# A change to a kernel

A Trainium2 kernel in Tile. Each change is traced through the code before it is run; then its result is given, and at the end why.

## The inputs

From the reference program:

~~~python
D_MODEL = 1024
BATCH = 1
SEQ = 1024
DEPTH = 2
CHUNK = 64
Q_BLOCK = 128
NORM_EPS = 1e-6
SB_HEADS = 8
SB_HEAD_DIM = 64
SB_WIDTH = SB_HEADS * SB_HEAD_DIM
POOL_WINDOWS = (2, 4, 8, 16)
POOL_GROUPS = len(POOL_WINDOWS)
POOL_WIDTH = D_MODEL - SB_WIDTH
POOL_GROUP_DIM = POOL_WIDTH // POOL_GROUPS
EVEN_IN_WIDTH = 3 * SB_WIDTH + POOL_WIDTH
EVEN_MIX_WIDTH = SB_WIDTH + POOL_WIDTH
GLA_HEADS = 4
GLA_KEY_WIDTH = D_MODEL // 2
GLA_VALUE_WIDTH = D_MODEL
GLA_KEY_DIM = GLA_KEY_WIDTH // GLA_HEADS
GLA_VALUE_DIM = GLA_VALUE_WIDTH // GLA_HEADS
GLA_GATE_RANK = 16
GLA_TAU = 16.0
ODD_IN_WIDTH = 2 * GLA_KEY_WIDTH + 2 * GLA_VALUE_WIDTH + GLA_GATE_RANK
FFN_HIDDEN = 2816
CONV_WIDTH = 3
N_EVEN = (DEPTH + 1) // 2
N_ODD = DEPTH // 2
kernel_name = "hybrid_stickbreak_pool_gla_convffn"
_drawn_inputs = setup_inputs
def setup_inputs(seed: int = 0) -> dict:
    key = jax.random.key(seed)
    ks = jax.random.split(key, 20)
    f32 = jnp.float32
    def nrm(k, shape, scale):
        return jax.random.normal(k, shape, f32) * scale
    return {
        "x": nrm(ks[0], (BATCH, SEQ, D_MODEL), 1.0),
        "mix_norm_even": 1.0 + nrm(ks[1], (N_EVEN, D_MODEL), 0.02),
        "w_in_even": nrm(ks[2], (N_EVEN, D_MODEL, EVEN_IN_WIDTH), D_MODEL ** -0.5),
        "sb_q_gain": 1.0 + nrm(ks[3], (N_EVEN, SB_HEAD_DIM), 0.02),
        "sb_k_gain": 1.0 + nrm(ks[4], (N_EVEN, SB_HEAD_DIM), 0.02),
        "pool_w": nrm(ks[5], (N_EVEN, POOL_GROUPS, POOL_GROUP_DIM, POOL_GROUP_DIM), POOL_GROUP_DIM ** -0.5),
        "pool_scale": 1.0 + nrm(ks[6], (N_EVEN, POOL_WIDTH), 0.1),
        "w_out_even": nrm(ks[7], (N_EVEN, EVEN_MIX_WIDTH, D_MODEL), EVEN_MIX_WIDTH ** -0.5),
        "mix_norm_odd": 1.0 + nrm(ks[8], (N_ODD, D_MODEL), 0.02),
        "w_in_odd": nrm(ks[9], (N_ODD, D_MODEL, ODD_IN_WIDTH), D_MODEL ** -0.5),
        "gla_w_a2": nrm(ks[10], (N_ODD, GLA_GATE_RANK, GLA_KEY_WIDTH), GLA_GATE_RANK ** -0.5),
        "gla_b_a": nrm(ks[11], (N_ODD, GLA_KEY_WIDTH), 0.01),
        "gla_o_gain": 1.0 + nrm(ks[12], (N_ODD, GLA_VALUE_DIM), 0.02),
        "w_out_odd": nrm(ks[13], (N_ODD, GLA_VALUE_WIDTH, D_MODEL), GLA_VALUE_WIDTH ** -0.5),
        "ffn_norm": 1.0 + nrm(ks[14], (DEPTH, D_MODEL), 0.02),
        "ffn_w_up": nrm(ks[15], (DEPTH, D_MODEL, 2 * FFN_HIDDEN), D_MODEL ** -0.5),
        "ffn_conv_w": nrm(ks[16], (DEPTH, CONV_WIDTH, 2 * FFN_HIDDEN), CONV_WIDTH ** -0.5),
        "ffn_conv_b": nrm(ks[17], (DEPTH, 2 * FFN_HIDDEN), 0.01),
        "ffn_w_down": nrm(ks[18], (DEPTH, FFN_HIDDEN, D_MODEL), FFN_HIDDEN ** -0.5),
    }
def setup_inputs(seed=0):
    import zlib
    import numpy as np
    out = dict(_drawn_inputs(seed))
    spreads = {}
    factors = {'mix_norm_even': 2.816,
     'sb_q_gain': 8.0,
     'sb_k_gain': 8.0,
     'mix_norm_odd': 3.473,
     'gla_b_a': 22.145,
     'gla_o_gain': 21.871,
     'ffn_norm': 2.878,
     'ffn_conv_b': 6.012}
    for name, (base, spread) in spreads.items():
        noise = np.random.default_rng([zlib.crc32(name.encode()), seed]).standard_normal(out[name].shape)
        drawn = base * np.exp(spread * noise) if base else spread * noise
        out[name] = __import__('jax').numpy.asarray(drawn.astype(out[name].dtype))
    for name, factor in factors.items():
        out[name] = (out[name] * factor).astype(out[name].dtype)
    return out
~~~

## The kernel

This version passes the check below. Parts that the changes do not touch are left out, as marked.

~~~python
import itertools
from contextlib import ExitStack
import numpy as np
import concourse.bass as bass
import concourse.tile as tile
from concourse import mybir
from concourse.masks import make_identity
from concourse._compat import with_exitstack
F32 = mybir.dt.float32
R32 = mybir.dt.float32r
AF = mybir.ActivationFunctionType
ALU = mybir.AluOpType
P = 128
T = 1024
D = 1024
KT = D // P
NT = T // P
EPS = 1e-6
MASK = 1e30
HEADS = 8
HD = 64
NPAIR = HEADS // 2
POOLG = 4
HALO = 16
GH = 4
GDK = 128
GDV = 256
RANK = 16
NCH = T // 64
TAU = 16.0
FH = 2816
FT = FH // P
FGROUP = 2
C_MIXE = 0
C_FFN0 = 8
C_MIXO = 16
C_FFN1 = 24
C_QG = 32
C_KG = 33
C_PS = 34
C_BA = 38
C_OG = 42
C_CONV = 44
NPAR = C_CONV + 2 * 4 * 2 * FT
# ... lines 45 to 67 left out
):
    nc = tc.nc
    V, S, G, PE = nc.vector, nc.scalar, nc.gpsimd, nc.tensor
    PSUM = bass.MemoryType.PSUM
    ctx.enter_context(tc.manual_schedule(engines={mybir.EngineType.PE}))
    const = ctx.enter_context(tc.tile_pool(name="const", bufs=1))
    wpool = ctx.enter_context(tc.tile_pool(name="wpool", bufs=2))
    hpool = ctx.enter_context(tc.tile_pool(name="hpool", bufs=16))
    small = ctx.enter_context(tc.tile_pool(name="small", bufs=2))
    xpool = ctx.enter_context(tc.tile_pool(name="xpool", bufs=11))
    psum = ctx.enter_context(tc.tile_pool(name="psum", bufs=1, space=PSUM))
    dram = ctx.enter_context(tc.tile_pool(name="dram", bufs=1, space=bass.MemoryType.DRAM))
    def slot(dtype, name):
        return xpool.tile([P, T], dtype, tag="x", name=name)
    turns = {}
    def share_out(**uses):
        turns.clear()
        turns.update({u: itertools.cycle(b) for u, b in uses.items()})
    def bank(tag):
        return psum.tile([P, 512], F32, tag=f"bank{next(turns[tag])}", name=tag)
    share_out(lin=(0, 1), z=(2, 3), t=(4, 5), d=(6, 7))
    HALVES = [slice(0, 512), slice(512, 1024)]
    ORDER = [0, 4, 1, 5, 2, 6, 3, 7]
    def load_split(src, pool=None, tags=("whi", "wlo", "wraw"), eng=None, nb=2, raw=None, parts=None):
        n = src.shape[1]
        pool = pool or wpool
        if raw is None:
            raw = (pool if len(tags) > 2 else wpool).tile([P, n], F32, tag=tags[2] if len(tags) > 2 else "wraw",
                                                      name="wraw", bufs=2 if "draw" in tags else 1)
        hi = pool.tile([P, n], R32, tag=tags[0], name="whi", bufs=nb)
        lo = pool.tile([P, n], R32, tag=tags[1], name="wlo", bufs=nb)
        def part(cs):
            nc.sync.dma_start(raw[:, cs], src[:, cs])
            S.copy(hi[:, cs], raw[:, cs])
            (eng or V).tensor_tensor(lo[:, cs], raw[:, cs], hi[:, cs].bitcast(F32), op=ALU.subtract)
        if parts is not None:
            parts.extend(lambda cs=cs: part(cs) for cs in HALVES)
        else:
            part(slice(0, n))
        return hi, lo
    def mm3(out, w, a, first, last):
        (wh, wl), (ah, al) = w, a
        n = len(out)
        for i in range(n):
            PE.matmul(out[i], wh, ah[i], start=first, stop=False)
        for i in range(n):
            PE.matmul(out[i], wh, al[i], start=False, stop=False)
        for i in range(n):
            PE.matmul(out[i], wl, ah[i], start=False, stop=last)
    def halves(t):
        return [t[:, cs] for cs in HALVES]
    def run(*gens):
        for g in gens:
            for _ in g:
                pass
    class Filler:
        def __init__(self):
            self.gens, self.debt = [], 0.0
        def add(self, *gens):
            self.gens += gens
        def fill(self, us):
            self.debt += us
            n = 0
            while n < len(self.gens) and self.debt > 0:
# ... lines 132 to 138 left out
                else:
                    self.debt -= c
            if not self.gens:
                self.debt = 0.0
        def drain(self, others=()):
            others = list(others)
            while self.gens:
                for c in self.gens.pop(0):
                    behind = [self.gens, others]
                    while c is None and any(behind):
                        q = behind[0] or behind[1]
                        try:
                            if next(q[0]) is not None:
                                break
                        except StopIteration:
# ... lines 154 to 160 left out
            self.gens, self.debt = [], 0.0
    def linear(src, h, evac, tag, ks=None, eng=None, late=None):
        w = load_split(src, eng=eng) if not isinstance(src, tuple) else src
        ks = ks or list(range(KT))
        ps = [bank(tag), bank(tag)]
        for n, k in enumerate(ks):
            sl = slice(k * P, (k + 1) * P)
            mm3(ps, (w[0][:, sl], w[1][:, sl]), (halves(h[k][0]), halves(h[k][1])),
                n == 0, n == len(ks) - 1)
            yield 1.3
        if late is not None:
            late.append(lambda: [evac(cs, p) for cs, p in zip(HALVES, ps)])
            return
        for cs, p in zip(HALVES, ps):
            evac(cs, p)
    def linear_h(src, h, evac, ks=None, eng=None, tag="lin"):
        w = load_split(src, eng=eng) if not isinstance(src, tuple) else src
        ks = ks or list(range(KT))
        for cs in HALVES:
            ps = bank(tag)
            for n, k in enumerate(ks):
                sl = slice(n * P, (n + 1) * P)
                mm3([ps], (w[0][:, sl], w[1][:, sl]), ([h[k][0][:, cs]], [h[k][1][:, cs]]),
                    n == 0, n == len(ks) - 1)
                yield 0.65
            evac(cs, ps)
    class Norm:
        def __init__(self, gain_col, acc_tile, sq_tile, add_eng=None):
            self.col, self.acc_tile, self.sq_tile = gain_col, acc_tile, sq_tile
            self.h, self.add_eng = [], add_eng
        def add(self, x, parts=None):
            k = len(self.h)
            hi = hpool.tile([P, T], R32, tag="h", name="h_hi")
            lo = hpool.tile([P, T], R32, tag="h", name="h_lo")
            g = pcol(self.col + k)
            for cs in parts or [slice(0, T)]:
                S.activation(hi[:, cs], x[:, cs], AF.Copy, scale=g)
                V.scalar_tensor_tensor(lo[:, cs], x[:, cs], g, hi[:, cs].bitcast(F32), op0=ALU.mult,
                                       op1=ALU.subtract)
            self.h.append((hi, lo))
            if k == 0:
# ... lines 202 to 205 left out
            S.activation(sq, x, AF.Square)
            (self.add_eng or (V if k == KT - 1 else G)).tensor_tensor(self.acc, self.acc, sq, op=ALU.add)
        def stats(self, tag):
            st = bank(tag)
            for j in range(NT):
                PE.matmul(st[:, 2 * j:2 * j + 2], self.acc[:, j * P:(j + 1) * P], ones[:, 0:2],
                          start=True, stop=True, skip_group_check=True)
            rt = small.tile([P, NT], F32, tag="rt", name="rt")
            S.activation(rt, st[:, 0:2 * NT].rearrange("p (j c) -> p j c", c=2)[:, :, 0],
                         AF.Sqrt, scale=1.0 / D, bias=epsc)
            V.reciprocal(rstd_tok, rt)
            self.dg = self.sq_tile()
            V.tensor_tensor(self.dg.rearrange("p (j m) -> p j m", m=P),
                            ident.unsqueeze(1).to_broadcast([P, NT, P]),
                            rstd_tok.unsqueeze(2).to_broadcast([P, NT, P]), op=ALU.mult)
        def spread(self, tags):
            for cs in HALVES:
                bc = bank(next(tags))
                PE.matmul(bc, ones, self.dg[:, cs], start=True, stop=True)
                S.copy(rstd_bc[:, cs], bc)
    class NormBlocks(Norm):
        def __init__(self, layer, gain_col, acc_tile, sq_tile):
            Norm.__init__(self, gain_col, acc_tile, sq_tile)
            self.layer, self.n = layer, 0
            self.b11, self.b12, self.b21, self.b22 = [], [], [], []
        def block(self, src, g=None):
            t = hpool.tile([P, T], R32, tag="h", name="blk")
            hi, lo = t[:, 0:512], t[:, 512:T]
            S.activation(hi, src, AF.Copy, scale=g)
            V.scalar_tensor_tensor(lo, src, g, hi.bitcast(F32), op0=ALU.mult, op1=ALU.subtract)
            return t
        def add(self, m, x):
            xs[m] = dram.tile([P, T], F32, tag=f"xs{self.layer}_{m}", name="xs")
            nc.sync.dma_start(xs[m], x)
            g = pcol(self.col + m)
            if m < KT // 2:
                self.b11.append(self.block(x[:, 0:512], g))
                self.b12.append(self.block(x[:, 512:T], g))
# ... lines 244 to 250 left out
            else:
                sq = self.sq_tile()
                S.activation(sq, x, AF.Square)
                V.tensor_tensor(self.acc, self.acc, sq, op=ALU.add)
            if m < KT // 2:
                S.activation(x, x, AF.Copy, scale=g)
    prm = const.tile([P, NPAR], F32, name="prm")
    nc.sync.dma_start(prm[:, 0:C_CONV], par[:, 0:C_CONV])
    cntc = const.tile([P, 4, 16], F32, name="cntc")
    ident = const.tile([P, P], F32, name="ident")
    make_identity(nc, ident)
    ones = const.tile([P, P], F32, name="ones")
    G.memset(ones, 1.0)
    epsc = const.tile([P, 1], F32, name="epsc")
    G.memset(epsc, EPS)
    ind2 = const.tile([P, 2], F32, name="ind2")
# ... lines 267 to 269 left out
    rstd_bc = const.tile([P, T], F32, name="rstd_bc")
    rstd_tok = const.tile([P, NT], F32, name="rstd_tok")
    nbig = const.tile([P, P], R32, name="nbig")
    later = const.tile([P, P], R32, name="later")
    def pcol(c):
        return prm[:, c:c + 1]
    ev = ExitStack()
    ep = ev.enter_context(tc.tile_pool(name="even", bufs=2, reuse_waits="tile"))
    def etile(tag, dtype=F32, n=T, bufs=2):
        return ep.tile([P, n], dtype, tag=tag, name=tag, bufs=bufs)
    tri = etile("pw", F32, 528)[:, 0:P]
    G.affine_select(out=tri, in_=ones, compare_op=ALU.is_ge, fill=0.0,
                    base=0, pattern=[[1, P]], channel_multiplier=-1)
    S.copy(later, tri)
    S.activation(nbig, ident, AF.Copy, scale=-MASK)
    norm = Norm(C_MIXE, lambda: slot(F32, "nacc"), lambda: etile("kl"), V)
    for k in range(KT):
        xt = slot(F32, "xt")
        if k == 0:
            pq, pk = [], []
            w_q0 = load_split(wqk[0], eng=G, parts=pq)
            w_k0 = load_split(wqk[NPAIR], eng=G, raw=etile("kg", F32, T, 1), parts=pk)
            for cs, p in zip(HALVES, (pq, pk)):
                nc.sync.dma_start(xt[:, cs], xT[0:P, cs])
                p[0]()
            pq[1]()
            pk[1]()
        else:
            nc.sync.dma_start(xt, xT[k * P:(k + 1) * P, :])
        norm.add(xt, HALVES if k == 0 else None)
    nc.sync.dma_start(prm[:, C_CONV:], par[:, C_CONV:])
    nc.sync.dma_start(cntc, cnt)
    h = norm.h
    vt = [None] * NPAIR
    def values(half):
        wt = [load_split(wv[half, c], ep if half == 0 else None, ("ath", "atl") if half == 0 else ("whi", "wlo"))
              for c in range(2)]
        for pp in range(2):
            vt[2 * half + pp] = [slot(R32, "vt") for _ in range(2)]
        for j in range(NT):
            ps = bank("lin")[:, 0:256]
            for k in range(KT):
                wh, wl = wt[k // 4]
                sl = slice((k % 4) * 256, (k % 4 + 1) * 256)
                ts_ = slice(j * P, (j + 1) * P)
                mm_h, mm_l = h[k][0][:, ts_], h[k][1][:, ts_]
                PE.matmul(ps, mm_h, wh[:, sl], start=k == 0, stop=False)
                PE.matmul(ps, mm_h, wl[:, sl], start=False, stop=False)
                PE.matmul(ps, mm_l, wh[:, sl], start=False, stop=k == KT - 1)
                yield 0.325
            rs = rstd_tok[:, j:j + 1]
            for pp in range(2):
                dst = vt[2 * half + pp][j // 4].rearrange("p (j h t d) -> p j h t d", j=4, h=2, t=2)[:, j % 4]
                src = ps[:, pp * P:(pp + 1) * P].rearrange("p (h d) -> p h d", h=2)
                S.activation(dst[:, :, 0, :], src, AF.Copy, scale=rs)
                V.scalar_tensor_tensor(dst[:, :, 1, :], src, rs, dst[:, :, 0, :].bitcast(F32),
                                       op0=ALU.mult, op1=ALU.subtract)
    rows = [(slice(64 * a, 64 * a + 64), slice(64 - 64 * a, 128 - 64 * a)) for a in range(2)]
    preps = {}
    W1, W2, W3, W4, W5 = 5, 4, 3, 3, 4
    def qk_prep(p, start=None):
        qg = slot(F32, "qg")
        sc = small.tile([P, 2, NT, 2], F32, tag="sc", name="sc")
        sqs = {}
        def square(i, cs, ps):
            sqs[i, cs.start] = sq = etile("sq", F32, 512, 2)
            S.activation(sq, ps, AF.Square)
        def stats(i):
            st = bank("t" if start is None else "d")
            for j in range(NT):
                sq = sqs[i, 512 * (j // 4)]
                PE.matmul(st[:, 2 * j:2 * j + 2], sq[:, (j % 4) * P:(j % 4 + 1) * P], ind2,
                          start=True, stop=True, skip_group_check=True)
            rb = rstd_tok.unsqueeze(2).to_broadcast([P, NT, 2])
            V.tensor_tensor(sc[:, i], st[:, 0:16].rearrange("p (j c) -> p j c", c=2), rb, op=ALU.mult)
            V.tensor_tensor(sc[:, i], sc[:, i], rb, op=ALU.mult)
        def q_evac(cs, ps):
            S.activation(qg[:, cs], ps, AF.Copy, scale=pcol(C_QG))
            square(0, cs, ps)
        kg = etile("kg", F32, T, 1)
        def k_evac(cs, ps):
            S.activation(kg[:, cs], ps, AF.Copy, scale=pcol(C_KG))
            square(1, cs, ps)
        if start is not None:
            yield from start(q_evac, k_evac)
            stats(0)
            yield 1.7
            yield None
        else:
            yield from linear_h(wqk[p], h, q_evac, eng=G)
            for _ in range(W1):
                yield None
            stats(0)
            yield 1.7
            yield from linear_h(wqk[NPAIR + p], h, k_evac, eng=G)
            for _ in range(W2):
                yield None
        stats(1)
        yield 1.7
        sf = sc.rearrange("p a j c -> p (a j c)")
        S.activation(sf, sf, AF.Sqrt, scale=1.0 / HD, bias=epsc)
        V.reciprocal(sf, sf)
        V.tensor_tensor(sc, sc, rstd_tok.unsqueeze(1).unsqueeze(3).to_broadcast([P, 2, NT, 2]), op=ALU.mult)
        qsc = small.tile([P, 2, NT * 2], F32, tag="qsc", name="qsc", bufs=3)
        V.tensor_scalar_mul(qsc[:, 0], sf[:, 0:16], HD ** -0.5)
        V.tensor_scalar_mul(qsc[:, 1], sf[:, 0:16], -(HD ** -0.5))
        yield None
        yield None
        rks = []
        for i in range(2):
            rk = etile("sq", F32, 512, 2)
            V.tensor_copy(rk.rearrange("p (j h d) -> p j h d", j=4, h=2),
                          sc[:, 1, 4 * i:4 * i + 4].unsqueeze(3).to_broadcast([P, 4, 2, HD]))
            rks.append(rk)
        for _ in range(W3):
            yield None
        for i, cs in enumerate(HALVES):
            bc = bank("t" if start is None else "d")
            for j in range(4):
                PE.transpose(bc[:, j * P:(j + 1) * P], rks[i][:, j * P:(j + 1) * P], ident)
            V.tensor_tensor(kg[:, cs], kg[:, cs], bc, op=ALU.mult)
        yield 1.7
        preps[p] = qg, kg, qsc
        if p == 0:
            stack(p, 0, (slice(0, 256), slice(256, T)), V)
        yield None
    heads = {}
    def stack(p, a, parts=(slice(0, T),), eng=G):
        qg, kg, qsc = preps[p]
        qs, kh, kl = etile("qs", R32), etile("kh", R32), etile("kl", R32)
        r, o = rows[a]
        for cs in parts:
            S.copy(kh[r, cs], kg[r, cs])
            S.copy(qs[r, cs], qg[r, cs])
            eng.tensor_tensor(kl[r, cs], kg[r, cs], kh[r, cs].bitcast(F32), op=ALU.subtract)
            eng.tensor_tensor(qs[o, cs], qg[r, cs], qs[r, cs].bitcast(F32), op=ALU.subtract)
            G.tensor_scalar(kh[o, cs], kh[r, cs].bitcast(F32), 1.0, 0.0, op0=ALU.mult, op1=ALU.add)
            G.tensor_scalar(kl[o, cs], kl[r, cs].bitcast(F32), 1.0, 0.0, op0=ALU.mult, op1=ALU.add)
        heads[p, a] = qs, kh, kl, qsc
    o_a = [None] * NPAIR
    o_b = [None] * POOLG
    o_d = {}
    SPILL = 2
    def pool_in(g):
        ob = o_b[g] = slot(F32, "o_b")
        yield from linear_h(wxb[g], h, lambda cs, ps: V.tensor_tensor(
            ob[:, cs], ps, rstd_bc[:, cs], op=ALU.mult), eng=G)
        w = 2 << g
        pooled = []
        for i in (1, 0):
            b0 = (512 - 16) * i
            n = 512 + 16 * i
            cur = ob[:, b0:b0 + n]
            for s in range(g + 1):
                d = 1 << s
                nx = etile("pw", F32, 528)
                if i == 0:
                    G.tensor_scalar(nx[:, 0:d], cur[:, 0:d], 1.0, 0.0, op0=ALU.mult, op1=ALU.add)
                    G.tensor_tensor(nx[:, d:n], cur[:, d:n], cur[:, 0:n - d], op=ALU.add)
                else:
                    G.tensor_tensor(nx[:, 2 * d:n], cur[:, 2 * d:n], cur[:, d:n - d], op=ALU.add)
                cur = nx
            if i == 0:
                G.tensor_tensor(cur[:, 0:16], cur[:, 0:16], cntc[:, g], op=ALU.mult)
            cs = HALVES[i]
            V.scalar_tensor_tensor(ob[:, cs], cur[:, n - 512:n], 1.0 / w, ob[:, cs],
                                   op0=ALU.mult, op1=ALU.subtract)
    def pool_out(g):
        ob = o_b[g]
        gh, gl = load_split(poolw[g], ep, ("gh", "gl"), nb=1)
        for cs in HALVES:
            ph, pl = etile("ph", R32, 512, 1), etile("pl", R32, 512, 1)
            S.copy(ph, ob[:, cs])
            V.tensor_sub(pl, ob[:, cs], ph.bitcast(F32))
            for _ in range(W4):
                yield None
            po = bank("t")
            mm3([po], (gh, gl), ([ph], [pl]), True, True)
            S.activation(ob[:, cs], po, AF.Copy, scale=pcol(C_PS + g))
            yield 0.65
        if g < SPILL:
            o_d[g] = dram.tile([P, T], F32, tag=f"ob{g}", name="ob")
            nc.sync.dma_start(o_d[g], ob)
    mix = [None] * KT
    x = [None] * KT
    first, last = [4, 5, 6, 0, 1, 2], [7, 3]
    def split_h(k):
        if k - NPAIR in o_d:
            return load_split(o_d[k - NPAIR], hpool, ("h", "h"), nb=16, eng=G)
        src = o_a[k] if k < NPAIR else o_b[k - NPAIR]
        mh = hpool.tile([P, T], R32, tag="h", name="mh")
        ml = hpool.tile([P, T], R32, tag="h", name="ml")
        S.copy(mh, src)
        (G if k == 6 else V).tensor_tensor(ml, src, mh.bitcast(F32), op=ALU.subtract)
        return mh, ml
    def out_first():
        for k in (4, 0, 5, 1, 6, 2):
            mix[k] = split_h(k)
            yield None
            yield None
        for m in range(KT - 1):
            if m == 2:
                yield from pool_out(POOLG - 1)
                mix[KT - 1] = split_h(KT - 1)
            yield from out_tile(m, load_split(woe[m]))
    def out_tile(m, w):
        x[m] = slot(F32, "x")
        nc.sync.dma_start(x[m], xT[m * P:(m + 1) * P, :])
        yield from linear_h(w, mix, lambda cs, ps: V.tensor_tensor(
            x[m][:, cs], x[m][:, cs], ps, op=ALU.add), ks=first)
    class Unit:
        pass
    units = []
    for p in range(NPAIR):
        for a in range(2):
            for g in range(NT // 2):
                grp = {"at": {}, "left": 0, "p": p, "a": a, "g": g}
                for iq in range(2):
                    above = None
                    for c in range((2 * g + iq) // 4, -1, -1):
                        u = Unit()
                        u.p, u.a, u.g, u.iq, u.c, u.grp, u.above = p, a, g, iq, c, grp, above
                        u.i = 2 * g + iq
                        u.k0, u.k1 = 512 * c, min((u.i + 1) * P, 512 * c + 512)
                        u.n = u.k1 - u.k0
                        grp["left"] += 1
                        units.append(u)
                        above = u
    def scores(u):
        qs, kh, kl, qsc = heads[u.p, u.a]
        n, first_ = u.n, u.above is None
        u.z = z = bank("z")[:, 0:n]
        lq = qs[:, u.i * P:(u.i + 1) * P]
        PE.matmul(z, lq, kh[:, u.k0:u.k1], start=True, stop=False)
        PE.matmul(z, lq, kl[:, u.k0:u.k1], start=False, stop=not first_)
        if first_:
            PE.matmul(z[:, n - P:n], nbig, later, start=False, stop=True)
        col = 2 * u.i + u.a
        u.pt = pt = etile("pt", F32, 513, 3)
        S.activation(pt[:, 0:n], z, AF.Sigmoid, scale=qsc[:, 1, col:col + 1])
        if first_:
            S.copy(pt[:, n:n + 1], ones[:, 0:1])
        S.activation(z, z, AF.Sigmoid, scale=qsc[:, 0, col:col + 1])
    def weights(u):
        n, pt, z, first_ = u.n, u.pt, u.z, u.above is None
        if not first_:
            V.tensor_copy(pt[:, n:n + 1], u.above.pt[:, 0:1])
        pr = pt[:, 0:n][:, ::-1]
        V.tensor_tensor_scan(pr, pr, z[:, ::-1], 1.0 if first_ else u.above.pt[:, 0:1],
                             op0=ALU.mult, op1=ALU.bypass)
        u.bt = etile("bt", F32, 512, 2)
        V.tensor_tensor(u.bt[:, 0:n], z, pt[:, 1:n + 1], op=ALU.mult)
    def transpose(u):
        tp = bank("t")
        nb = u.n // P
        for jj in range(nb):
            PE.transpose(tp[:, jj * P:(jj + 1) * P], u.bt[:, jj * P:(jj + 1) * P], ident)
        at = u.grp["at"]
        if u.c not in at:
            at[u.c] = (ep.tile([P, 4, 256], R32, tag="ath", name="ath"),
                       ep.tile([P, 4, 256], R32, tag="atl", name="atl"))
        ah, al = at[u.c]
        qsl = slice(u.iq * P, u.iq * P + P)
        tv = tp[:, 0:u.n].rearrange("p (j q) -> p j q", q=P)
        S.copy(ah[:, 0:nb, qsl], tv)
        V.tensor_sub(al[:, 0:nb, qsl], tv, ah[:, 0:nb, qsl].bitcast(F32))
    def outputs(grp):
        p, a, g, at = grp["p"], grp["a"], grp["g"], grp["at"]
        po = bank("d")[:, 0:256]
        nj = 2 * g + 2
        for j in range(nj):
            vv = vt[p][j // 4].rearrange("p (j h d) -> p j h d", j=4, h=2)[:, j % 4, a]
            q0 = P if j == nj - 1 else 0
            ah, al = at[j // 4]
            PE.matmul(po[:, q0:], vv, ah[:, j % 4, q0:], start=j == 0, stop=False,
                      skip_group_check=True)
            PE.matmul(po[:, q0:], vv, al[:, j % 4, q0:], start=False, stop=j == nj - 1,
                      skip_group_check=True)
        vl = small.tile([P, 256], F32, tag="ov", name="ov", bufs=1)
        S.copy(vl[0:64], po[64:128])
        if o_a[p] is None:
            o_a[p] = slot(F32, "o_pair")
        V.tensor_add(o_a[p][64 * a:64 * a + 64, g * 256:(g + 1) * 256], po[0:64], vl[0:64])
    def start_qk(q_evac, k_evac):
        pss = [bank("lin"), bank("lin"), bank("t"), bank("t")]
        for k in range(KT):
            sl = slice(k * P, (k + 1) * P)
            for i, w in enumerate((w_q0, w_k0)):
                mm3(pss[2 * i:2 * i + 2], (w[0][:, sl], w[1][:, sl]),
                    (halves(h[k][0]), halves(h[k][1])), k == 0, k == KT - 1)
        norm.stats("d")
        for cs, ps in zip(HALVES, pss[0:2]):
            q_evac(cs, ps)
        for cs, ps in zip(HALVES, pss[2:4]):
            k_evac(cs, ps)
        yield None
    v0 = values(0)
    fl = Filler()
    prep1 = qk_prep(1)
    fl.add(v0)
    for c in qk_prep(0, start_qk):
        if c is None:
            fl.fill(4.0)
    norm.spread(itertools.repeat("d"))
    fl.drain()
    fl.add(prep1)
    fl.fill(5.2)
    share_out(lin=(0, 1), z=(2, 3, 6), t=(4, 5), d=(7,))
    seg = {
        (0, 0): [(prep1, 21.0)],
        (0, 1): [(pool_in(0), 10.4), (pool_in(1), 10.4)],
        (1, 0): [(qk_prep(2), 26.0), (pool_out(0), 1.3)],
        (1, 1): [(values(1), 20.7), (pool_out(1), 1.3)],
        (2, 0): [(qk_prep(3), 26.0)],
        (2, 1): [(pool_in(2), 10.4), (pool_in(3), 10.4)],
        (3, 0): [(pool_out(2), 1.3), (out_first(), 57.0)],
        (3, 1): [],
    }
    RATES = [0.915, 0.656, 0.822, 0.93, 0.975, 0.8, 0.743]
    F1, F2 = 0.442, 0.5
    FIX = 0
    cols = {}
    for u in units:
        cols[u.p, u.a] = cols.get((u.p, u.a), 0) + u.n + FIX
    cols[3, 0] += cols[3, 1]
    cur = None
    pend = None
    LAG = 2
    N = len(units)
    for s in range(-LAG, N):
        rate = 0.0
        if s + LAG < N:
            u = units[s + LAG]
            if (u.p, u.a) != cur:
                if (u.p, u.a) != (3, 1):
                    todo = seg[u.p, u.a]
                    if cur is not None:
                        fl.drain([g for g, _ in todo])
                        fl.add(*(g for g, _ in todo))
                    per_col = RATES[2 * u.p + u.a] * sum(t for _, t in todo) / cols[u.p, u.a]
                if u.a == 0:
                    stack(u.p, 1)
                elif u.p + 1 < NPAIR:
                    stack(u.p + 1, 0)
                cur = (u.p, u.a)
# ... lines 615 to 625 left out
        fl.fill(rate * F2)
        if done is not None:
            outputs(done)
        fl.fill(rate * (1 - F1 - F2))
    w_last = load_split(woe[KT - 1], ep, ("qs", "kh"))
    fl.drain()
    outputs(pend)
    mix[NPAIR - 1] = split_h(NPAIR - 1)
    run(out_tile(KT - 1, w_last))
    share_out(lin=(0, 1), z=(2, 3), t=(4, 5), d=(6, 7))
    xs = [None] * KT
    norm = NormBlocks(0, C_FFN0, lambda: slot(F32, "nacc"), lambda: slot(F32, "nsq"))
    ws = [load_split(w) for w in wol]
    ev.close()
    def add_tiles(ws, acts, tags, ms):
        n = len(ws)
        pss = {m: [bank(next(tags)), bank(next(tags))] for m in ms}
        for i, cs in enumerate(HALVES):
            for m in ms:
                sl = slice(m * P, (m + 1) * P)
                for k in range(n):
                    mm3([pss[m][i]], (ws[k][0][:, sl], ws[k][1][:, sl]),
                        ([acts[k][0][:, cs]], [acts[k][1][:, cs]]), k == 0, k == n - 1)
                V.tensor_tensor(x[m][:, cs], x[m][:, cs], pss[m][i], op=ALU.add)
    def accumulate(ws, acts, tags, after=None):
        for m in range(KT):
            add_tiles(ws, acts, tags, [m])
            if after is not None:
                after(m)
    def ffn(layer, nm, after, ow, mixt, onward=None):
        ev = ExitStack()
        up = ev.enter_context(tc.tile_pool(name=f"up{layer}", bufs=1, reuse_waits="tile"))
        T0, T1 = HALVES
        def ut(name, n=T, dtype=R32):
            return up.tile([P, n], dtype, name=name, tag=name)
        def raw_a(i):
            raw = wpool.tile([P, T], F32, tag="wraw", name="wraw", bufs=1)
            nc.sync.dma_start(raw, wup[layer, i])
            hi = wpool.tile([P, T], R32, tag="whi", name="whi")
            lo = wpool.tile([P, T], R32, tag="wlo", name="wlo")
            S.copy(hi, raw)
            V.tensor_sub(lo, raw, hi.bitcast(F32))
            return raw, hi, lo
# ... lines 669 to 671 left out
        def load_a(i):
            raws[i], *A[i] = raw_a(i)
            nc.sync.dma_start(raw_g, wup[layer, FT + i])
        def sum12(i):
            V.tensor_tensor(s12[:, T0], raw_g[:, T0], raw_g[:, T1], op=ALU.add)
            V.tensor_tensor(s12[:, T1], s12[:, T0], raws[i][:, T0], op=ALU.subtract)
        def sum34(i):
            V.tensor_tensor(s34[:, T0], raws[i][:, T0], raw_g[:, T0], op=ALU.subtract)
            V.tensor_tensor(s34[:, T1], raws[i][:, T1], s12[:, T1], op=ALU.subtract)
        def split(hi, lo, src):
            S.copy(hi, src)
            V.tensor_sub(lo, src, hi.bitcast(F32))
        def split_s12():
            split(s12h, s12l, s12)
        def split_s34():
            split(s34h, s34l, s34)
        def split_a22():
            split(a22[:, T0], a22[:, T1], raw_g[:, T1])
        tags = itertools.cycle(("lin", "z", "t", "d"))
        def prod(a, rt, ps, first=True):
            for k in range(4):
                sl = slice(k * P, (k + 1) * P)
                (wh, wl), (ah, al) = (a[0][:, sl], a[1][:, sl]), (rt[k][:, T0], rt[k][:, T1])
                for n, (w, m) in enumerate(((wh, ah), (wh, al), (wl, ah))):
                    PE.matmul(ps, w, m, start=first and k == 0 and n == 0, stop=k == 3 and n == 2,
                              skip_group_check=True)
        rhs = {n: [None] * 4 for n in ("T1", "T2", "T3", "T4")}
        def rblock(n, k):
            if n == "T4" and k < 3:
                t = slot(R32, "T4")
            elif n == "T1":
                t = hpool.tile([P, T], R32, tag="h", name="blk")
            else:
                t = ut(f"{n}_{k}")
            src = {"T1": x[k][:, T0], "T3": x[k][:, T1], "T2": x[k + 4][:, T1], "T4": x[k + 4][:, T0]}[n]
            split(t[:, T0], t[:, T1], src)
            rhs[n][k] = t
        def rsums(k):
            lo_, hi_, g = x[k], x[k + 4], pcol(nm.col + k + 4)
            V.tensor_tensor(lo_[:, T0], lo_[:, T1], lo_[:, T0], op=ALU.subtract)
            V.scalar_tensor_tensor(lo_[:, T1], hi_[:, T1], g, lo_[:, T1], op0=ALU.mult, op1=ALU.subtract)
            V.scalar_tensor_tensor(hi_[:, T1], hi_[:, T1], g, lo_[:, T0], op0=ALU.mult, op1=ALU.subtract)
            V.scalar_tensor_tensor(hi_[:, T0], hi_[:, T0], g, hi_[:, T1], op0=ALU.mult, op1=ALU.subtract)
        def scaled(dst, cs):
            V.tensor_tensor(dst, dst, rstd_bc[:, cs], op=ALU.mult)
        class Pair:
            def __init__(self, i):
                self.i = i
                tmp, self.ua, self.ug = tm[i % 2], us[2 * i % 3], us[(2 * i + 1) % 3]
                self.p1, self.u2, self.u3 = tmp[:, T0], tmp[:, T1], tmp[:, T0]
                self.A, self.B, self.C, self.D = (bank(t) for t in ("lin", "z", "t", "d"))
            def P1(self):
                self.ah, self.al = A.pop(self.i)
                prod((self.ah, self.al), nm.b11, self.A)
                S.copy(self.p1, self.A)
            def P5(self):
                prod((s12h[:, T0], s12l[:, T0]), rhs["T1"], self.B)
            def P6(self):
                prod((s12h[:, T1], s12l[:, T1]), rhs["T2"], self.A, False)
                S.copy(self.u2, self.A)
            def P2(self):
                prod((self.ah[:, T1], self.al[:, T1]), nm.b21, self.C)
                V.tensor_tensor(self.ua[:, T0], self.p1, self.C, op=ALU.add)
            def P7(self):
                prod((s34h[:, T0], s34l[:, T0]), rhs["T3"], self.A, False)
                S.copy(self.u3, self.A)
                V.tensor_tensor(self.ug[:, T1], self.u3, self.B, op=ALU.add)
            def P4(self):
                prod((a22[:, T0], a22[:, T1]), rhs["T4"], self.D)
            def D21(self):
                V.tensor_tensor(self.ug[:, T0], self.u3, self.D, op=ALU.add)
            def P3(self):
                prod((s34h[:, T1], s34l[:, T1]), nm.b22, self.B, False)
                V.tensor_tensor(self.ua[:, T1], self.u2, self.B, op=ALU.add)
        def conv(m, u, c):
            b = C_CONV + (layer * 2 * FT + m) * 4
            S.activation(c, u, AF.Identity, scale=pcol(b + 2), bias=pcol(b + 3))
            V.scalar_tensor_tensor(c[:, 1:], u[:, :T - 1], pcol(b + 1), c[:, 1:],
                                   op0=ALU.mult, op1=ALU.add)
            V.scalar_tensor_tensor(c[:, 2:], u[:, :T - 2], pcol(b), c[:, 2:],
                                   op0=ALU.mult, op1=ALU.add)
        first = []
        for i, hl, raw, tag in ((0, (s12h, s12l), s12, "lin"), (FT, (s34h, s34l), s34, "z")):
            nc.sync.dma_start(raw, wup[layer, i])
            split(*hl, raw)
            first.append((hl, [bank(tag), bank(tag)]))
        def plain_tile(w, ps, n):
            k = ORDER[n]
            rt = (nm.b11[k], nm.b12[k]) if k < 4 else (nm.b21[k - 4], nm.b22[k - 4])
            sl = slice(k * P, (k + 1) * P)
            mm3(ps, (w[0][:, sl], w[1][:, sl]), ([t[:, T0] for t in rt], [t[:, T1] for t in rt]),
                n == 0, n == KT - 1)
        def first_tile(n):
            for w, ps in first:
                plain_tile(w, ps, n)
        def plain(i, tags):
            w, ps = raw_a(i)[1:], [bank(t) for t in tags]
            for n in range(KT):
                plain_tile(w, ps, n)
            return ps
        otags = itertools.cycle("td")
        add_tiles(ow, mixt, otags, ORDER[:2])
        for n, m in enumerate(ORDER):
            if n >= 2:
                add_tiles(ow, mixt, otags, [m])
# ... lines 777 to 786 left out
        ps = plain(1, "td")
        nm.spread(iter("dt"))
        us = []
        def evacuate(ps):
            us.append(slot(F32, "u"))
            for cs, b in zip(HALVES, ps):
                V.tensor_tensor(us[-1][:, cs], b, rstd_bc[:, cs], op=ALU.mult)
        for b in [b for _, b in first] + [ps]:
            evacuate(b)
        ps = plain(FT + 1, ("lin", "z"))
# ... lines 797 to 807 left out
        def first_down():
            for f, raw in ((0, s12), (1, s34)):
                w = load_split(wdn[layer, f])
                nc.sync.dma_start(raw, acts[f])
                t = [hpool.tile([P, T], R32, tag="h", name="act") for g in ("ahi", "alo")]
                S.copy(t[0], raw)
                V.tensor_sub(t[1], raw, t[0].bitcast(F32))
                down.append((w, t))
        for i in range(FT):
# ... lines 817 to 858 left out
            act = dram.tile([P, T], F32, tag=f"act{layer}_{i}", name="act")
# ... lines 860 to 866 left out
        dn = ev.enter_context(tc.tile_pool(name=f"dn{layer}", bufs=2, reuse_waits="tile"))
        tags = itertools.cycle(("lin", "z", "t", "d"))
        f = 0
        for gi, n in enumerate(DGROUPS):
            last = gi == len(DGROUPS) - 1
            ws, hl = [], []
            for _ in range(n):
                if gi == 0:
                    w, t = down[f]
                else:
                    w = load_split(wdn[layer, f], dn, ("dhi", "dlo", "draw"), nb=6)
                    a32 = dn.tile([P, T], F32, tag="a32", name="a32")
                    nc.sync.dma_start(a32, acts[f])
                    if last:
                        t = [wpool.tile([P, T], R32, tag=g, name="act") for g in ("whi", "wlo")]
                    else:
                        t = [hpool.tile([P, T], R32, tag="h", name="act") for g in ("ahi", "alo")]
# ... lines 884 to 896 left out
    DGROUPS = [2, 3, 3, 3, 3, 3, 3, 2]
# ... lines 898 to 900 left out
    late = []
    k32s = {}
    def onward(load):
        return linear(load(wok[0]), norm.h, lambda cs, ps: V.tensor_tensor(
            k32s[0][:, cs], ps, rstd_bc[:, cs], op=ALU.mult), "lin",
            late=late)
# ... lines 907 to 909 left out
    op = ev.enter_context(tc.tile_pool(name="odd", bufs=1, reuse_waits="tile"))
    h = norm.h
    def t32(name, shape=(P, T)):
        return op.tile(list(shape), F32, tag="t32", name=name, bufs=3)
    alow = op.tile([P, T], R32, name="alow")
    w2s = op.tile([P, GH * GDK], R32, name="w2s")
    gate, qhl, vhl, sr = {}, {}, {}, {}
    atok = small.tile([P, NT, RANK], F32, tag="atok", name="atok", bufs=1)
    def k_proj(hd, **kw):
        k32 = k32s[hd] = t32("k32")
        yield from linear(wok[hd], h, lambda cs, ps: V.tensor_tensor(
            k32[:, cs], ps, rstd_bc[:, cs], op=ALU.mult), "lin", **kw)
    def q_proj(hd):
        q32 = t32("q32")
        yield from linear(woq[hd], h, lambda cs, ps: V.scalar_tensor_tensor(
            q32[:, cs], ps, GDK ** -0.5, rstd_bc[:, cs], op0=ALU.mult, op1=ALU.mult), "z")
        qh = op.tile([P, T], R32, tag="qh", name="qh")
        ql = op.tile([P, T], R32, tag="ql", name="ql")
        S.copy(qh, q32)
        V.tensor_sub(ql, q32, qh.bitcast(F32))
        qhl[hd] = (qh, ql)
    def r_proj(hd, f):
        r32 = slot(F32, "r32")
        yield from linear(wor[2 * hd + f], h, lambda cs, ps: V.tensor_tensor(
            r32[:, cs], ps, rstd_bc[:, cs], op=ALU.mult), ("lin", "z")[f])
        S.activation(r32, r32, AF.Silu)
        sr[hd, f] = r32
    def r_proj_h(hd, f):
        r32 = sr[hd, f] = slot(F32, "r32")
        def evac(cs, ps):
            V.tensor_tensor(r32[:, cs], ps, rstd_bc[:, cs], op=ALU.mult)
            S.activation(r32[:, cs], r32[:, cs], AF.Silu)
        yield from linear_h(wor[2 * hd + f], h, evac, tag="z")
    def v_proj(hd):
        n = GDV + (RANK if hd == 0 else 0)
        wt = [load_split((wov0 if hd == 0 else wov[hd - 1])[c]) for c in range(2)]
        vh = [op.tile([P, 4, GDV], R32, tag="vm", name="vh", bufs=4) for _ in range(2)]
        vl = [op.tile([P, 4, GDV], R32, tag="vm", name="vl", bufs=4) for _ in range(2)]
# ... lines 948 to 976 left out
        for jh, cs in enumerate(HALVES):
# ... lines 978 to 983 left out
    def gates(hd):
        ba = pcol(C_BA + hd)
        l1, l2 = t32("l1"), t32("l2")
        for i, cs in enumerate(HALVES):
# ... lines 988 to 995 left out
        dec = small.tile([P, NCH], F32, tag="dec", name="dec")
# ... lines 997 to 1003 left out
        S.activation(l1, l1, AF.Exp, scale=1.0 / TAU)
        S.activation(dec, dec, AF.Exp, scale=1.0 / TAU)
        gate[hd] = (l1, dec)
    def keys(hd):
        k32, (e, _) = k32s[hd], gate[hd]
        V.tensor_tensor(k32, k32, e, op=ALU.mult)
        kdh = op.tile([P, NT, GDK], R32, tag="kdh", name="kdh")
        kdl = op.tile([P, NT, GDK], R32, tag="kdl", name="kdl")
# ... lines 1012 to 1021 left out
    def recur(hd, kd, fl, us):
# ... lines 1023 to 1025 left out
        ss = small.tile([P, NT], F32, tag="ss", name="ss")
        st_prev = None
        todo = None
        def read(j, sh, sl_):
            po = bank("t")
            ts_ = slice(j * P, (j + 1) * P)
            shf, slf = sh.rearrange("p a d -> p (a d)"), sl_.rearrange("p a d -> p (a d)")
            PE.matmul(po, qh[:, ts_], shf, start=True, stop=False)
            PE.matmul(po, ql[:, ts_], shf, start=False, stop=False)
            PE.matmul(po, qh[:, ts_], slf, start=False, stop=True)
            oj = oraw[j // 4][:, j % 4]
            S.copy(oj[0:64], po[0:64, 0:GDV])
            S.copy(oj[64:128], po[64:128, GDV:512])
            jk = small.tile([P, GDV], F32, tag="ov", name="junk", bufs=1)
            S.activation(jk, oj, AF.Square, accum_out=ss[:, j:j + 1])
        for j in range(NT):
            sh = op.tile([P, 2, GDV], R32, tag="sh", name="sh", bufs=2)
            sl_ = op.tile([P, 2, GDV], R32, tag="sl", name="sl", bufs=2)
            for half in range(2):
# ... lines 1045 to 1051 left out
                st = op.tile([P, GDV], F32, tag="state", name="state", bufs=2)
# ... lines 1053 to 1067 left out
    def gated(hd, oraw, ss, pool=None, tag="vm", nb=4):
        S.activation(ss, ss, AF.Sqrt, scale=1.0 / GDV, bias=epsc)
# ... lines 1070 to 1074 left out
        for f in range(2):
            mixt.append([(pool or op).tile([P, T], R32, tag=tag, name=n, bufs=nb) for n in ("mh", "ml")])
        for jh, cs in enumerate(HALVES):
# ... lines 1078 to 1088 left out
    def out_weights(hd):
        return [load_split(woo[2 * hd]), load_split(woo[2 * hd + 1], op, ("dhi", "dlo"), nb=1)]
# ... lines 1091 to 1103 left out
    for _ in range(3):
        next(q)
    run(g)
    for _ in range(3):
# ... lines 1108 to 1111 left out
    for _ in range(4):
# ... lines 1113 to 1144 left out
def _tiles(w):
    k, m = w.shape
    return np.ascontiguousarray(
        w.reshape(k // P, P, m // P, P).transpose(2, 1, 0, 3).reshape(m // P, P, k))
def _vtiles(w):
    k, m = w.shape
    return np.ascontiguousarray(
        w.reshape(2, 4, P, m // 256, 256).transpose(3, 0, 2, 1, 4).reshape(m // 256, 2, P, 1024))
def _cols(v):
    return v.reshape(-1, P).T
def kernel(**inputs):
# ... lines 1156 to 1162 left out
    par = np.concatenate(
        [
            _cols(a["mix_norm_even"][0]), _cols(a["ffn_norm"][0]),
            _cols(a["mix_norm_odd"][0]), _cols(a["ffn_norm"][1]),
            np.tile(a["sb_q_gain"][0], 2)[:, None], np.tile(a["sb_k_gain"][0], 2)[:, None],
# ... lines 1168 to 1178 left out
        "wqk": _tiles(wie[:, :1024]), "wv": _vtiles(wie[:, 1024:1536]), "wxb": _tiles(wie[:, 1536:]),
        "poolw": a["pool_w"][0], "woe": _tiles(np.concatenate([woe_[512:896], woe_[:384]])), "wol": np.stack([woe_[896:], woe_[384:512]]),
# ... lines 1181 to 1189 left out
    args = [nc.dram_tensor(k, v.shape, _mybir.dt.from_np(v.dtype), kind="ExternalInput").ap()
            for k, v in arrays.items()]
    out = nc.dram_tensor("out_yT", (D, T), _mybir.dt.from_np(np.dtype("float32")), kind="ExternalOutput").ap()
# ... lines 1193 to 1197 left out
~~~

## The check

Each version is built for the chip and then run in the instruction-level simulator with its race detector on. The run must end, and the outputs must be finite and agree with the reference within bounds. A version can fail by a data race, a semaphore race, a deadlock, NaN or inf, wrong values, a read of memory that it has not written, or a refusal by the build. The simulator fills memory that was never written with NaN and refuses most reads of bytes that still belong to an earlier tile. Tile gives a tile its slot at its first write; tiles of one tag take their slots in the order in which the code first writes them, while other ready work may be reordered; a deadlock over slots is found when the kernel is built.

## Change 1, to the kernel above

~~~diff
--- before.py
+++ after.py
@@ -326,7 +326,7 @@
                                        op0=ALU.mult, op1=ALU.subtract)
     rows = [(slice(64 * a, 64 * a + 64), slice(64 - 64 * a, 128 - 64 * a)) for a in range(2)]
     preps = {}
-    W1, W2, W3, W4, W5 = 5, 4, 3, 3, 4
+    W2, W3, W4 = 4, 3, 3
     def qk_prep(p, start=None):
         qg = slot(F32, "qg")
         sc = small.tile([P, 2, NT, 2], F32, tag="sc", name="sc")
@@ -357,11 +357,12 @@
             yield None
         else:
             yield from linear_h(wqk[p], h, q_evac, eng=G)
-            for _ in range(W1):
-                yield None
+            keys_ = linear_h(wqk[NPAIR + p], h, k_evac, eng=G)
+            for _ in range(KT):
+                yield next(keys_)
             stats(0)
             yield 1.7
-            yield from linear_h(wqk[NPAIR + p], h, k_evac, eng=G)
+            yield from keys_
             for _ in range(W2):
                 yield None
         stats(1)
@@ -409,7 +410,6 @@
     o_a = [None] * NPAIR
     o_b = [None] * POOLG
     o_d = {}
-    SPILL = 2
     def pool_in(g):
         ob = o_b[g] = slot(F32, "o_b")
         yield from linear_h(wxb[g], h, lambda cs, ps: V.tensor_tensor(
@@ -434,20 +434,23 @@
             cs = HALVES[i]
             V.scalar_tensor_tensor(ob[:, cs], cur[:, n - 512:n], 1.0 / w, ob[:, cs],
                                    op0=ALU.mult, op1=ALU.subtract)
-    def pool_out(g):
+    def pool_out(g, late=False):
         ob = o_b[g]
-        gh, gl = load_split(poolw[g], ep, ("gh", "gl"), nb=1)
+        gh, gl = load_split(poolw[g], ep, ("gh", "gl"), nb=2)
+        if late:
+            ph, pl = (hpool.tile([P, T], R32, tag="h", name=n) for n in ("ph", "pl"))
+        else:
+            ph, pl = (wpool.tile([P, T], R32, tag=t, name=n) for t, n in (("whi", "ph"), ("wlo", "pl")))
+        S.copy(ph, ob)
+        V.tensor_sub(pl, ob, ph.bitcast(F32))
+        for _ in range(W4):
+            yield None
         for cs in HALVES:
-            ph, pl = etile("ph", R32, 512, 1), etile("pl", R32, 512, 1)
-            S.copy(ph, ob[:, cs])
-            V.tensor_sub(pl, ob[:, cs], ph.bitcast(F32))
-            for _ in range(W4):
-                yield None
             po = bank("t")
-            mm3([po], (gh, gl), ([ph], [pl]), True, True)
+            mm3([po], (gh, gl), ([ph[:, cs]], [pl[:, cs]]), True, True)
             S.activation(ob[:, cs], po, AF.Copy, scale=pcol(C_PS + g))
             yield 0.65
-        if g < SPILL:
+        if not late:
             o_d[g] = dram.tile([P, T], F32, tag=f"ob{g}", name="ob")
             nc.sync.dma_start(o_d[g], ob)
     mix = [None] * KT
@@ -460,23 +463,37 @@
         mh = hpool.tile([P, T], R32, tag="h", name="mh")
         ml = hpool.tile([P, T], R32, tag="h", name="ml")
         S.copy(mh, src)
-        (G if k == 6 else V).tensor_tensor(ml, src, mh.bitcast(F32), op=ALU.subtract)
+        V.tensor_sub(ml, src, mh.bitcast(F32))
         return mh, ml
     def out_first():
-        for k in (4, 0, 5, 1, 6, 2):
+        p1, p0 = pool_out(1, True), pool_out(0, True)
+        next(p1)
+        mix[0], mix[6] = split_h(0), split_h(6)
+        next(p0)
+        mix[1], mix[2] = split_h(1), split_h(2)
+        yield None
+        t0 = out_tile(0, load_split(woe[0]), True)
+        for p, k in ((p1, 5), (p0, 4)):
+            yield next(t0)
+            yield next(t0)
+            yield from p
             mix[k] = split_h(k)
-            yield None
-            yield None
-        for m in range(KT - 1):
+        yield from t0
+        for m in range(1, KT - 1):
             if m == 2:
-                yield from pool_out(POOLG - 1)
                 mix[KT - 1] = split_h(KT - 1)
             yield from out_tile(m, load_split(woe[m]))
-    def out_tile(m, w):
+    def out_tile(m, w, both=False):
         x[m] = slot(F32, "x")
         nc.sync.dma_start(x[m], xT[m * P:(m + 1) * P, :])
-        yield from linear_h(w, mix, lambda cs, ps: V.tensor_tensor(
-            x[m][:, cs], x[m][:, cs], ps, op=ALU.add), ks=first)
+        for css in [HALVES] if both else [[cs] for cs in HALVES]:
+            pss = [bank("lin") for _ in css]
+            for n, k in enumerate((0, 1, 2, 6, 5, 4)):
+                sl = slice(first.index(k) * P, (first.index(k) + 1) * P)
+                mm3(pss, (w[0][:, sl], w[1][:, sl]), [[t[:, cs] for cs in css] for t in mix[k]], n == 0, n == 5)
+                yield 0.65 * len(css)
+            for cs, ps in zip(css, pss):
+                V.tensor_tensor(x[m][:, cs], x[m][:, cs], ps, op=ALU.add)
     class Unit:
         pass
     units = []
@@ -577,12 +594,12 @@
     share_out(lin=(0, 1), z=(2, 3, 6), t=(4, 5), d=(7,))
     seg = {
         (0, 0): [(prep1, 21.0)],
-        (0, 1): [(pool_in(0), 10.4), (pool_in(1), 10.4)],
-        (1, 0): [(qk_prep(2), 26.0), (pool_out(0), 1.3)],
-        (1, 1): [(values(1), 20.7), (pool_out(1), 1.3)],
+        (0, 1): [(pool_in(3), 10.4), (pool_in(2), 10.4)],
+        (1, 0): [(pool_out(3), 1.3), (qk_prep(2), 26.0)],
+        (1, 1): [(pool_out(2), 1.3), (values(1), 20.7)],
         (2, 0): [(qk_prep(3), 26.0)],
-        (2, 1): [(pool_in(2), 10.4), (pool_in(3), 10.4)],
-        (3, 0): [(pool_out(2), 1.3), (out_first(), 57.0)],
+        (2, 1): [(pool_in(1), 10.4), (pool_in(0), 10.4)],
+        (3, 0): [(out_first(), 59.6)],
         (3, 1): [],
     }
     RATES = [0.915, 0.656, 0.822, 0.93, 0.975, 0.8, 0.743]
~~~

### Trace

1. The hunks in order.
 - W constants: `W1` and `W5` go.
 - `qk_prep`: the key projection becomes `keys_`. Eight of its trips come before `stats(0)`, touching `whi`/`wlo` and a lin bank.
 - `SPILL` goes.
 - `pool_out`: `gh`/`gl` get 2 buffers. `ph`/`pl` become full-width tiles in `h` (late) or in `whi`/`wlo`. The DRAM spill now depends on `late`.
 - `split_h`: the subtract for a source not in `o_d` is always on VectorE.
 - `out_first`: new order, with both late pools woven into tile 0.
 - `out_tile`: its own loop, k order 0,1,2,6,5,4, with an option for both lin banks.
 - `seg`: pools 3 and 2 early, 1 and 0 late; the budget of (3,0) is 59.6.

2. `qk_prep`, tag `sq` (2 slots). `linear_h` yields after each k, and `evac` runs only when the generator resumes after the eighth yield. `for _ in range(KT): yield next(keys_)` makes exactly 8 trips, so it stops before the first `k_evac`. Would a ninth trip matter? `square(1, ...)` would then want an `sq` slot before `stats(0)` had read the two query tiles, while those reads sat later in PE's fixed order. With 8 trips, `stats(0)` is issued first and the slots free up.

3. Banks in the same place. q uses lin 0 and 1, k uses 0 and 1 again. Half 0 of k waits for the evacuation of q's half 0, which was written earlier. `stats(0)` uses a t bank, so it does not touch the lin group. Half 1 of k follows the first `k_evac` in program order, on bank 1, whose q evacuation came earlier still.

4. `kg` (1 slot). `prep1` must not write it before `stack(0, 1)` reads the old one. `fl.fill(5.2)` buys about 8 or 9 trips of 0.65. The first `k_evac` needs 16 query trips and 8 key trips plus a stats yield, so `stack(0, 1)`, issued at the first unit, comes first. For p = 2 and 3, `stack(p-1, 1)` is issued on entry to (p-1, 0), before that prep is added.

5. `whi`/`wlo` (2 slots) in segment (1,0). The generators are `pool_out(3)` then `qk_prep(2)`. `ph` takes one slot, q's weights the other; k's weights are third and need one of the two free. Could k's matmuls come before pool_out's on PE? The body of `fill` is partly left out, but it starts at `n = 0` on each call. One column costs 0.822·27.3/4608 = 0.0049 us, so a unit gives at most 2.5 us. Three `None`s span about three fills, a few query trips, well below the 16 trips that precede k's load. pool_out's matmuls come first.

6. The same tag in (1,1), `pool_out(2)` then `values(1)`. This is tighter: `values` holds two `whi` tiles for its whole life, and trip k = 4 reads `wt[1]`. With `ph` still live, that matmul placed before pool_out's would be a cycle. How much of (1,0) is left at the boundary? The fills supply 0.822·27.3 = 22.4 us, while qk_prep costs 20.8 + 5.1 and pool_out 1.3, 27.2 in all. About 4.8 us remain, so `qk_prep(2)` is near the end of its keys.

7. `drain(others)` then runs those keys out and meets the W2 `None`s. Its inner loop calls `next(q[0])` on `others`. The `None`s therefore carry `pool_out(2)` through its three waits to its first matmuls, then to the other half, and then end it and may start `values(1)`. No `None` is left between q's and k's weights, so pool_out cannot take a slot between them.

8. Had qk_prep ended early, the fills would start fresh: rate 0.0044 per column, first units of 128 and 256 columns. The debts of 0.25, 0.28, 0.03 and 0.50 let `values` make 1, 1, 0 and 2 trips, k = 0..3, all on `wt[0]`; the next fill of 0.57 goes to pool_out's matmuls. Even that order avoids k = 4, narrowly. The exact bookkeeping of `fill` lies partly in left out lines.

9. `h` (16 slots). At (3,0) the leftovers are `pool_in` trips, which never yield None, so `out_first` starts only after the last read of `norm.h`. Writes: p1's `ph`/`pl` 2, mix0 2, mix6 2, p0's 2, mix1 2, mix2 2, mix5 2, mix4 2, total 16. mix7 at m = 2 needs two more: p1's pair is free, since its matmuls came before mix5. mix3 at the end takes p0's pair. The final 16 are the eight mix pairs.

10. Who writes each mix before `out_tile(0)` reads it? `t0` is advanced twice (k = 0, 1), then p1 finishes and mix5 is set; twice more (k = 2, 6), then p0 and mix4; then k = 5, 4. mix0, 1, 2 and 6 were set earlier. `first.index(k)` gives 3,4,5,2,1,0, which agrees with `woe` rows 512:896 then 0:384. `mm3` receives a pair of lists of the length of `pss`. Flags: `n == 0` and `n == 5` cover six trips.

11. Banks of t0: it holds lin 0 and 1 while pool_out uses t and the units use z, t and d. No other generator takes lin then, so no `start` hits an open group. Each late `po` is evacuated by `S.activation`, written right after its matmuls.

12. Spills. `o_d` gets keys 3 and 2; `split_h(7)` and `split_h(6)` find them, and `split_h(5)` and `split_h(4)` take `o_b[1]` and `o_b[0]` after scaling. The Trainium skill (DMA: Bandwidth & Descriptors) says a DMA that reads what an earlier one wrote must wait on its semaphore; here both pass through one tracked DRAM tile, in write-then-read order. The scaled in-place write to `ob` follows the whole-tile `S.copy` and `V.tensor_sub`, which Tile orders by their overlap.

13. `x` (11 slots). (1,0): vt 4, o_a 2, qg 2, o_b 2, 10 in all. (1,1): vt 6, o_a 2, qg 1, and `o_b[2]` spilled, 9. (2,1): vt 4, o_a 3, qg 1, o_b 2, 10. (3,0) at x[0]: vt 2, o_a[3], o_b 2 and x[0] are 6; by x[6], vt 2, o_a[3] and seven x are 10. It fits.

14. Legality and space. `gh`/`gl` double 512-byte tiles for +1 KiB, while `ph`/`pl` of 2 KiB each leave the even pool, so SBUF use falls. No GpSimd operand is in PSUM. The pool's `cntc[:, 3]` was loaded before (0,1). Whether a left out line names `W1`, `W5` or `SPILL` cannot be seen; no printed line does.

15. Weighing up. No printed line gives a fault. The riskiest new access is the `whi`/`wlo` use by `ph`/`pl` next to `values(1)`. It is closed by the `drain` loop over `others`, which pushes pool_out's matmuls onto PE first, and the fallback count stops at k = 3. The forecast is a pass, the remaining doubt being a slot deadlock through the unseen part of `fill`.

Verdict before the run: it passes the check (chance of passing: 84 in 100).

### Result

The version read memory that it had not written, or went out of bounds.

~~~text
RuntimeError: Attempt to read data for sbuf tensor o_pair_2680 (id: 352) accessed memory that's potentially conflicting with
  - o_b_1283 (line 81, id: 172)
~~~

## Trying a fix

The message says that a read of `o_pair_2680` touches bytes last held by `o_b_1283`: part of an attention pair tile had not been written when it was read. In `out_first`, `next(p1)` and `next(p0)` swallow their `None`, so the very first trip already runs `split_h(2)`. That trip comes in the fills of the step that scores the first unit of (3,0). With `LAG = 2`, the last unit of (2,1) is then not yet through `weights`, so `outputs` for its group, which writes columns 768:1024 of `o_a[2]`, is still to come. The old code put ten `None`s before `split_h(2)`; the line `mix[1], mix[2] = split_h(1), split_h(2)` set the fault off. A repair must place the split after those `outputs`. Pairs 0 and 1 are long complete, and `mix[3]` already follows `outputs(pend)`. Putting k = 2 last in `out_tile` leaves the most room while keeping both pools woven in.

~~~diff
--- before.py
+++ after.py
@@ -471,5 +471,5 @@
         mix[0], mix[6] = split_h(0), split_h(6)
         next(p0)
-        mix[1], mix[2] = split_h(1), split_h(2)
+        mix[1] = split_h(1)
         yield None
         t0 = out_tile(0, load_split(woe[0]), True)
@@ -479,4 +479,5 @@
             yield from p
             mix[k] = split_h(k)
+        mix[2] = split_h(2)
         yield from t0
         for m in range(1, KT - 1):
@@ -489,5 +490,5 @@
         for css in [HALVES] if both else [[cs] for cs in HALVES]:
             pss = [bank("lin") for _ in css]
-            for n, k in enumerate((0, 1, 2, 6, 5, 4)):
+            for n, k in enumerate((0, 1, 6, 5, 4, 2)):
                 sl = slice(first.index(k) * P, (first.index(k) + 1) * P)
                 mm3(pss, (w[0][:, sl], w[1][:, sl]), [[t[:, cs] for cs in css] for t in mix[k]], n == 0, n == 5)
~~~

Four trips of 1.3 and four of 0.65, 7.8 us, now precede the split. The first four units of (3,0) supply about 1280 · 0.0048 = 6.15 us after the drain resets the debt, and the missing `outputs` likely falls within those four steps. The `h` count stays 16 and `x` peaks at 11 with `o_a[2]` held longer. `mix[5]` and `mix[4]` still precede their trips. The doubt is the unseen pacing and a second fault behind this one. Chance of passing: 85 in 100.

The patched version passed the check.

The run confirms that moving `split_h(2)` later, together with the new k order, clears the read; it tested neither alone, and the patched version was not run on a chip. This cures the fault by pacing that rests partly on left out lines; no printed test counts pair 2's groups. It gives up an early `mix[2]`, and a wait on the group count before the split would be firmer. "`x` peaks at 11" is false: in code order the count in (3,0) peaks at 10, on entry and again at `x[6]`, where `vt[3]` holds two slots, `o_a[3]` one and the `x` tiles seven.

## Why change 1 failed

The deciding rule comes from the code and the message: Tile orders a read only after writes issued before it, so the place in the code of a generator's trip decides what it reads. The message names no pair; the pass after only `split_h(2)` was moved, with its trips, bears out pair 2.

The passing kernel was protected, as far as the printed lines show, by the `yield None` pairs before `split_h(2)`; how `fill` passes over a `None` stands in left out lines.

By the code a chip would be harmed (not run): `mix[2]` would carry stale pool data into the output.

The trace in hindsight. Step 10 went wrong. It asked who writes each mix and closed with "mix0, 1, 2 and 6 were set earlier". It never asked who had finished writing `o_a[2]`, the source that `split_h(2)` reads.

`for s in range(-LAG, N)`, `u = units[s + LAG]` and `outputs(done)` placed after a fill show that the outputs trail the segment change. Even the first (3,0) unit buys 128 · 0.743 · 59.6 / 9216, about 0.6 us of filler, so `out_first` starts at once.

Step 9 listed mix2 among the writes without dating its source. Step 13 has the same error: it counts only two `vt` tiles at (3,0), though the pending output still reads `vt[2]` and writes `o_a[2]`. Three more make at most 9 of 11 slots, so its verdict on space stands.

Step 4 has a smaller slip: it says `stack(p-1, 1)` is issued before the prep is added, but `fl.add(...)` stands above `stack(u.p, 1)` in the loop. Adding a generator runs none of it, and `k_evac` is many trips away, so its conclusion stands.

Step 15's "No printed line gives a fault" is false for the reason given for step 10. Step 1 recorded the new order of `out_first`, but no step compared the ten removed `yield None` with the lag. The patched version restores that distance with filler trips instead.

To carry over. When a change reorders filler generators and drops yields ahead of a read, date the last write of the tile being read against the main loop's lag, starting from the generator's first resume.
